# A change to a kernel

A Trainium2 kernel in raw Bass for eight cores. Each change is traced through the code before it is run; then its result is given, and at the end why.

## The inputs

From the reference program:

~~~python
D_MODEL = 1024
BATCH = 1
SEQ = 2048
DEPTH = 1
MIX_WIDTH = D_MODEL
ATTN_WIDTH = MIX_WIDTH // 2
POOL_WIDTH = MIX_WIDTH - ATTN_WIDTH
DIFF_HEADS = 4
DIFF_HEAD_DIM = ATTN_WIDTH // (2 * DIFF_HEADS)
DIFF_V_DIM = 2 * DIFF_HEAD_DIM
POOL_WINDOWS = (2, 4, 8, 16)
POOL_GROUPS = len(POOL_WINDOWS)
POOL_GROUP_DIM = POOL_WIDTH // POOL_GROUPS
MEM_LEN = 256
CROSS_HEADS = 4
CROSS_HEAD_DIM = D_MODEL // CROSS_HEADS
D_FF = 4 * D_MODEL
ROPE_THETA = 10000.0
EPS = 1e-6
Q_BLOCK = 128
NEG_INF = -1e30
IN_COLS = 3 * ATTN_WIDTH + POOL_WIDTH
kernel_name = 'hymba_diffattn_pool_crossmem_layer'
_drawn_inputs = setup_inputs
def setup_inputs(seed: int = 0) -> dict:
    key = jax.random.key(seed)
    ks = jax.random.split(key, 24)
    L, D = DEPTH, D_MODEL
    return {
        'x': jax.random.normal(ks[0], (BATCH, SEQ, D), jnp.float32),
        'mem': jax.random.normal(ks[1], (BATCH, MEM_LEN, D), jnp.float32),
        'norm_mix_pre': _gain(ks[2], (L, D)),
        'w_in': _nrm(ks[3], (L, D, IN_COLS), D),
        'lambda_q1': 0.1 * jax.random.normal(ks[4], (L, DIFF_HEAD_DIM), jnp.float32),
        'lambda_k1': 0.1 * jax.random.normal(ks[5], (L, DIFF_HEAD_DIM), jnp.float32),
        'lambda_q2': 0.1 * jax.random.normal(ks[6], (L, DIFF_HEAD_DIM), jnp.float32),
        'lambda_k2': 0.1 * jax.random.normal(ks[7], (L, DIFF_HEAD_DIM), jnp.float32),
        'subln_gain': _gain(ks[8], (L, DIFF_V_DIM)),
        'pool_w': _nrm(ks[9], (L, POOL_GROUPS, POOL_GROUP_DIM, POOL_GROUP_DIM), POOL_GROUP_DIM),
        'pool_scale': 1.0 + 0.1 * jax.random.normal(ks[10], (L, POOL_WIDTH), jnp.float32),
        'w_out': _nrm(ks[11], (L, MIX_WIDTH, D), MIX_WIDTH),
        'norm_mix_post': _gain(ks[12], (L, D)),
        'norm_cross_pre': _gain(ks[13], (L, D)),
        'norm_mem': _gain(ks[14], (L, D)),
        'w_cq': _nrm(ks[15], (L, D, D), D),
        'w_ckv': _nrm(ks[16], (L, D, 2 * D), D),
        'w_co': _nrm(ks[17], (L, D, D), D),
        'norm_cross_post': _gain(ks[18], (L, D)),
        'norm_mlp_pre': _gain(ks[19], (L, D)),
        'w_up': _nrm(ks[20], (L, D, D_FF), D),
        'w_down': _nrm(ks[21], (L, D_FF, D), D_FF),
        'norm_mlp_post': _gain(ks[22], (L, D)),
    }
def setup_inputs(seed=0):
    import zlib
    import numpy as np
    out = dict(_drawn_inputs(seed))
    spreads = {}
    factors = {'lambda_k1': 3.617,
     'lambda_q2': 3.838,
     'subln_gain': 5.472,
     'norm_mix_post': 3.946,
     'norm_cross_pre': 4.543,
     'norm_mem': 3.268,
     'norm_cross_post': 47.537,
     'norm_mlp_pre': 56.551,
     'norm_mlp_post': 85.33}
    for name, (base, spread) in spreads.items():
        noise = np.random.default_rng([zlib.crc32(name.encode()), seed]).standard_normal(out[name].shape)
        drawn = base * np.exp(spread * noise) if base else spread * noise
        out[name] = __import__('jax').numpy.asarray(drawn.astype(out[name].dtype))
    for name, factor in factors.items():
        out[name] = (out[name] * factor).astype(out[name].dtype)
    return out
~~~

## The kernel

This version passes the check below. Parts that the changes do not touch are left out, as marked.

~~~python
from contextlib import ExitStack
import math
import numpy as np
import concourse.bass as bass
from concourse import mybir
F32 = mybir.dt.float32
F32R = mybir.dt.float32r
ALU = mybir.AluOpType
ACT = mybir.ActivationFunctionType
AX = mybir.AxisListType
CORES = 8
P = 128
D = 1024
S = 2048
KD = D // P
TILES = S // P
X_HALVES = (slice(0, KD // 2), slice(KD // 2, KD))
HEADS = 4
HD = 64
COMPS = 2 * HEADS
VD = 2 * HD
AW = HEADS * VD
GROUPS = 4
WINDOWS = (2, 4, 8, 16)
HALO = max(WINDOWS)
SPAN = HALO + P
OWN = 2 * SPAN
CH = 4
CHD = D // CH
MEM = 256
# ... lines 31 to 34 left out
BANK = 512
TOK = 2 * P
# ... lines 37 to 43 left out
STEPS = ([("ck", h) for h in range(CH)] + [("mix", n) for n in MIX_ORDER] + [("cv", 0), ("cv", 1)]
         + [("cq", h) for h in range(CH)] + [("cv", 2), ("cv", 3)] + [("co", n) for n in range(KD // 2)] + [("up", 0)]
         + [s for i in range(1, FFU) for s in (("up", i), ("down", i - 1))] + [("down", FFU - 1)])
# ... lines 47 to 53 stand in the diff
def raw_uses(j):
    return sum(raw_slot(i) == raw_slot(j) for i in range(j + 1))
def ring_slot(j):
    if j >= AT["up", 0]:
        return (j - AT["up", 0] - 1) % (RING + 1)
    if j < CH:
        return 3 if j % 2 else KEY_SLOT
    return j % RING
ROWS = [(h, r, c) for r in range(2) for h in range(HEADS) for c in range(2)]
ROW = {row: i for i, row in enumerate(ROWS)}
CHUNKS = (2, 4)
A_CHUNKS = 2 * HEADS * CHUNKS[0]
TOTAL_CHUNKS = A_CHUNKS + 2 * HEADS * CHUNKS[1]
AT_BANK, O_BANK = 6, 7
A_BANKS, FIRST_BANKS, B_BANKS = (3, 4, 5), (5, 0, 3, 4, O_BANK, AT_BANK, 2, 5, 0, 3, 4, 5), (0, 3, 4, 1, 5)
CHUNK_BANK = ([A_BANKS[n % len(A_BANKS)] for n in range(A_CHUNKS)] + list(FIRST_BANKS)
              + [B_BANKS[n % len(B_BANKS)] for n in range(TOTAL_CHUNKS - A_CHUNKS - len(FIRST_BANKS))])
VALUE_STEPS = [(h, r, n) for r in range(2) for h in range(HEADS) for n in range(CHUNKS[r])]
# ... lines 72 to 78 left out
def first_chunk(i):
    return sum(CHUNKS[r] for _, r, _ in ROWS[:i])
# ... lines 81 to 84 left out
def gap_after(t, what):
# ... lines 86 to 89 left out
    row = (h, 0, c) if h < HEADS else None
# ... lines 91 to 100 left out
def product(pe, out, w_hi, w_lo, x_hi, x_lo, start, stop):
    pe.matmul(out, w_hi, x_lo, start=start, stop=False)
    pe.matmul(out, w_hi, x_hi, start=False, stop=False)
    return pe.matmul(out, w_lo, x_hi, start=False, stop=stop)
# ... lines 105 to 114 left out
def build(nc, a, out):
    with ExitStack() as stack:
# ... lines 117 to 122 left out
        KEYS, VALUES, WORK, SIDE = (first + 4 * sum(sizes[:n]) for n in range(4))
# ... lines 124 to 169 left out
        o_n = [place(f"o_n{r}", SIDE, at, AW) for r, at in enumerate((7168, 8704))]
        o_junk = place("o_junk", SIDE, 9216, VD)
# ... lines 172 to 174 left out
        e0_b = [place(f"e0_b{b}", region, 0, 4, BANK) for b, region in enumerate((WORK, SIDE))]
        e1_b = place("e1_b", WORK, 2048, 4, BANK)
        aT_b = [place(f"aT_b{s}", SIDE, 6144 + BANK * s, 4, P) for s in range(2)]
        mem_raw = place("mem_raw", SIDE, 0, KD, MEM)
        mT_hi = place("mT_hi", WORK, 4096, KD, MEM, dtype=F32R)
# ... lines 180 to 186 stand in the diff
        ckT_hi = place("ckT_hi", KEYS, 0, KD, MEM, dtype=F32R)
        ckT_lo = place("ckT_lo", KEYS, 2048, KD, MEM, dtype=F32R)
        cv_hi = place("cv_hi", KEYS, 4096, MT, D, dtype=F32R)
        cv_lo = place("cv_lo", KEYS, 6144, MT, D, dtype=F32R)
# ... lines 191 to 196 left out
        cross_max, cross_shift, cross_sum, cross_inv = (shaped(at[:, n:n + 8], (2, CH)) for n in range(208, 240, 8))
# ... lines 198 to 202 left out
        hT_hi = place("hT_hi", SIDE, 7680, KD, TOK, dtype=F32R)
        hT_lo = place("hT_lo", SIDE, 11776, KD, TOK, dtype=F32R)
# ... lines 205 to 242 left out
        ps = stack.enter_context(nc.psum_tensor("banks", [P, 8, BANK], F32))
# ... lines 244 to 253 left out
        q_mm, u_mm, k_mm, v_mm = sem("q_mm"), sem("u_mm"), sem("k_mm"), sem("v_mm")
# ... lines 255 to 268 left out
        scores_mm, chunk_maxed, shift_done, exp_done = (sem("scores_mm"), sem("chunk_maxed"), sem("shift_done"),
                                                        sem("exp_done"))
# ... lines 271 to 276 left out
        ring_hi_done, ring_lo_done, step_mm, half_mm = (sem("ring_hi_done"), sem("ring_lo_done"), sem("step_mm"),
                                                        sem("half_mm"))
        ck_hi_done, ck_lo_done = sem("ck_hi_done"), sem("ck_lo_done")
# ... lines 280 to 285 left out
        xT_mm, hT_hi_done, hT_lo_done = sem("xT_mm"), sem("hT_hi_done"), sem("hT_lo_done")
# ... lines 287 to 296 left out
        U_BANK = (3, 4, 5, 6)
        Q_BANK = (6, 7)
        SPREAD_BANK = 7
        def k_bank(t):
            return {1: 5, TILES - 2: 3, TILES - 1: 4}.get(t, 0)
        def x_buffer(t):
            return 2 if t == TILES - 1 else t % 2
# ... lines 304 to 310 stand in the diff
        PT_BANK = ((6, 7), (0, 1))
        COT_BANK = (2, 3, 4, 5)
        def tall_bank(kind, n):
            return ps[:, TALL_BANK[kind][n % 4]]
        XT = [(norm, r, bank, range(n * KD // len(banks), (n + 1) * KD // len(banks)))
              for norm in range(2) for r, banks in enumerate(XT_BANK[norm]) for n, bank in enumerate(banks)]
        def xt_groups(norm, tile):
            return [(n, bank, ks) for n, (m, r, bank, ks) in enumerate(XT) if (m, r) == (norm, tile)]
# ... lines 319 to 331 left out
        with nc.Block() as block:
            @block.sync
            def _(sp):
                def w_load(what):
                    if what > W_V:
                        sp.wait_ge(w_lo_done, KD * (W_K + 1 if what == W_Q else W_Q + 1))
                    for n in range(KD // 2):
                        ks = slice(2 * n, 2 * n + 2)
                        sp.dma_start(w_raw[what][:, ks], a["w_in"][what][:, ks]).then_inc(w_in[n], 16)
# ... lines 341 to 343 left out
                def half_load(t, n):
                    ks = X_HALVES[n]
                    landed = (x_raw_1_in if t else x_raw_in) if n else x_half_in[t]
                    sp.dma_start(raw_rows(t)[:, ks], a["xT"][t][:, ks]).then_inc(landed, 16)
# ... lines 348 to 354 left out
                def row_load(what):
# ... lines 356 to 358 left out
                    rows = a["x" if what[0] == "key" else "mem"][what[1] * P:(what[1] + 1) * P, :]
                    sp.dma_start(x_row, rows).then_inc(x_row_in, 16)
# ... lines 361 to 374 left out
                for n in range(4):
                    ks = slice(2 * n, 2 * n + 2)
                    sp.dma_start(own_raw[:, ks], a["own_xT"][:, ks]).then_inc(own_in[n], 16)
# ... lines 378 to 407 left out
                    if ("mem", t - MEM_AFTER) in STAT:
                        row_load(("mem", t - MEM_AFTER))
                sp.wait_ge(x_lo_done, 2 * TILES)
# ... lines 411 to 423 stand in the diff
                    unit_load(j)
                sp.wait_ge(scores_mm, TOTAL_CHUNKS)
                sp.dma_start(x_own, a["own_x"].rearrange("(t p) n -> p t n", p=P)).then_inc(x_own_in, 16)
# ... lines 427 to 432 left out
                for j in range(8, AT["up", 0]):
                    unit_load(j)
                sp.wait_ge(step_mm, AT["cv", 2] + 1)
                sp.dma_start(gain_mlp_post, a["norm_mlp_post"].partition_broadcast(P)).then_inc(mlp_gain_in, 16)
                for j in range(AT["up", 0], len(STEPS)):
# ... lines 438 to 445 left out
            def _(pool):
# ... lines 447 to 491 left out
            def _(act):
# ... lines 493 to 504 left out
                def own_split(n):
                    ks = slice(2 * n, 2 * n + 2)
                    act.wait_ge(own_in[n], 16)
                    act.activation(own_hi[:, ks], own_raw[:, ks], ACT.Copy).then_inc(own_hi_done, 1)
# ... lines 509 to 514 left out
                def x_split_half(t, n):
                    ks = X_HALVES[n]
                    act.activation(x_hi[x_buffer(t)][:, ks], raw_rows(t)[:, ks], ACT.Copy).then_inc(x_hi_done, 1)
                def x_split(t):
# ... lines 519 to 521 left out
                    else:
                        act.wait_ge(v_mm, t - 1)
                    for n in range(2):
                        x_split_half(t, n)
                def q_high(r):
                    act.wait_ge(qT_mm, r + 1)
                    act.wait_ge(ms_done, STAT["own", 2] + 1)
                    for c in range(2):
                        source = by_block(ps[c * HD:(c + 1) * HD, Q_BANK[r]])
                        for half in (c, 1 - c):
                            done = act.activation(q1[r][half * HD:(half + 1) * HD, c], source,
                                                  ACT.Copy, scale=HD ** -0.5)
                    done.then_inc(q_hi_done, 1)
                def k_high(t):
                    act.wait_ge(kT_mm, t + 1)
                    for c in range(2):
                        part = slice(c * HD, (c + 1) * HD)
                        done = act.activation(kst[part, c:COMPS:2, t], by_block(ps[part, 2]), ACT.Copy)
                    done.then_inc(k_hi_done, 1)
                def value_copy(step):
                    n = VS[step]
                    act.wait_ge(aT_mm, n + 1)
# ... lines 544 to 550 stand in the diff
                    if c == 0 and h >= 2:
                        act.wait_ge(aT_mm, VS[h - 2, r, CHUNKS[r] - 1] + 1)
                    if c == 1 and h:
                        act.wait_ge(combined, combines_after(h - 1, r, CHUNKS[r] - 1))
                    if (h, r) == (0, 1):
# ... lines 556 to 562 stand in the diff
                                       ).then_inc(exp_done, 1)
                def v_copy(t):
                    act.wait_ge(v_mm, t + 1)
# ... lines 566 to 568 left out
                def m_high(n):
                    ks = slice(n * 4, n * 4 + 4)
                    act.wait_ge(m_normed, n * 4 + 4)
                    act.wait_ge(k_mm, TILES)
                    act.activation(mT_hi[:, ks], mem_raw[:, ks], ACT.Copy).then_inc(mT_hi_done, 1)
# ... lines 574 to 578 left out
                def gap(t, what):
                    row, moved, _ = gap_after(t, what)
                    if moved:
                        value_copy(moved)
                    if row:
                        exps(row)
                def o_copy(h):
                    act.wait_ge(value_mm, VS[h, 1, 3] + 1)
                    act.activation(o_n[1][:, h * VD:(h + 1) * VD], ps[:, O_BANK, :VD], ACT.Copy).then_inc(o_copied, 1)
                    act.wait_ge(o_copied, h + 2)
                    o_squares(1, h)
                def tall_high(kind, n, dst, done, scale=1.0):
                    act.wait_ge(step_mm, AT[kind, n] + 1)
                    act.activation(dst, tall_bank(kind, n), ACT.Copy, scale=scale).then_inc(done, 1)
# ... lines 593 to 599 stand in the diff
                        act.wait_ge(scores_mm, first_chunk(ROW[j - 2, 1, 1] + 1))
                    elif j == CH + 2:
                        act.wait_ge(combined, combines_after(HEADS - 1, 1, 3))
                        act.wait_ge(aT_mm, VS[2, 1, 3] + 1)
                    else:
                        act.wait_ge(step_mm, j - RING + (j < AT["up", 0]))
                    act.activation(ring_hi[ring_slot(j)], raws[raw_slot(j)], ACT.Copy).then_inc(ring_hi_done, 1)
# ... lines 607 to 622 left out
                for t in range(TAIL):
# ... lines 624 to 630 left out
                    if t == U_AFTER + 4:
                        act.wait_ge(y_mm, 1)
                        for g in range(GROUPS):
                            done = act.activation(y_hi[:, g], ps[:, 6 + g // 2, g % 2 * TOK:(g % 2 + 1) * TOK],
                                                  ACT.Copy, scale=pool_scale[:, g:g + 1])
                        done.then_inc(y_hi_done, 1)
# ... lines 637 to 690 left out
                k_high(TILES - 1)
                m_high(1)
                v_copy(TILES - 3)
# ... lines 694 to 729 stand in the diff
                        o_copy(HEADS - 1)
                for r in range(2):
                    act.wait_ge(oT_mm, r + 1)
# ... lines 733 to 745 left out
                def hT_high(norm, r, gain):
                    for n, bank, ks in xt_groups(norm, r):
                        act.wait_ge(xT_mm, n + 1)
# ... lines 749 to 755 stand in the diff
                                   ACT.Copy).then_inc(cv_hi_done, 1)
                def pT_high(r):
                    for j in range(2):
# ... lines 759 to 761 left out
                split(8)
                z_square("mix_z", 0, "mix", 0, z_mix)
                split(9)
                z_square("mix_z", 1, "mix", 0, z_mix)
                split(10)
# ... lines 767 to 769 left out
                split(11)
                split(12)
# ... lines 772 to 802 left out
                act.activation(up_rows, ps[:, UP_ROWS_BANK], ACT.Copy).then_inc(up_rows_copied, 1)
                for s in range(AT["up", 0], len(STEPS)):
                    kind, n = STEPS[s]
                    if kind == "up":
                        act.wait_ge(step_mm, s + 1)
                        if n >= 2:
                            act.wait_ge(sq_done, n - 1)
                        act.activation(relu[n % 2], tall_bank("up", n), ACT.Relu).then_inc(relu_done, 1)
                        act.wait_ge(sq_done, n + 1)
                        if n >= 4:
                            act.wait_ge(step_mm, AT["down", n - 4] + 1)
# ... lines 814 to 824 left out
            def _(dve):
# ... lines 826 to 830 left out
                def own_low(n):
                    ks = slice(2 * n, 2 * n + 2)
# ... lines 833 to 835 left out
                def x_low_half(t, n):
                    ks = X_HALVES[n]
# ... lines 838 to 863 left out
                def q_low(r):
                    dve.wait_ge(q_hi_done, r + 1)
                    dve.wait_ge(q2_zeroed, 2)
                    for c in range(2):
                        part = slice(c * HD, (c + 1) * HD)
                        done = dve.scalar_tensor_tensor(q2[r][part, c], by_block(ps[part, Q_BANK[r]]), HD ** -0.5,
                                                        f32(q1[r][part, c]), ALU.mult, ALU.subtract)
                    done.then_inc(q_lo_done, 1)
                def k_low(t):
                    dve.wait_ge(k_hi_done, t + 1)
                    for c in range(2):
                        part, other = slice(c * HD, (c + 1) * HD), slice((1 - c) * HD, (2 - c) * HD)
                        done = dve.tensor_tensor(kst[other, c:COMPS:2, t], by_block(ps[part, 2]),
                                                 f32(kst[part, c:COMPS:2, t]), ALU.subtract)
                    done.then_inc(k_lo_done, 1)
                def u_scale():
                    dve.wait_ge(u_mm, 1)
                    dve.wait_ge(spread_copied, 1)
                    for g in range(GROUPS):
                        done = dve.tensor_tensor(u_a[:, g].rearrange("p r n -> p (r n)"), ps[:, U_BANK[g], :OWN],
                                                 own_rstd_b, ALU.mult)
                    done.then_inc(u_scaled, 1)
# ... lines 886 to 894 left out
                def pool_means():
                    dve.wait_ge(window_step, GROUPS + 1)
                    dve.wait_ge(pool_in, 32)
                    for n, buffer in enumerate((u_b, u_a)):
                        own = buffer[:, n:GROUPS:2, :, HALO:]
                        for r in range(2):
                            done = dve.tensor_tensor(own[:, :, r], own[:, :, r], inv_count[:, n:GROUPS:2, r], ALU.mult)
                        done.then_inc(pooled_step, 1)
                    dve.wait_ge(pooled_step, 2)
                    for n, buffer in enumerate((u_b, u_a)):
                        for r in range(2):
                            mine = pooled[:, n:GROUPS:2, r]
                            done = dve.tensor_tensor(mine, buffer[:, n:GROUPS:2, r, HALO:], mine, ALU.subtract)
                    done.then_inc(pooled_step, 1)
# ... lines 909 to 912 left out
                def row_max(row, ns=None):
                    _, r, _ = row
                    i = ROW[row]
                    at, n_chunks = first_chunk(i), CHUNKS[r]
                    for n in ns or range(n_chunks):
                        dve.wait_ge(scores_mm, at + n + 1)
                        scores = ps[:, CHUNK_BANK[at + n]]
                        m = n - (n_chunks - 2)
                        if m < 0:
                            dve.tensor_reduce(chunk_max[:, i, n:n + 1], scores, AX.X, ALU.max).then_inc(chunk_maxed, 1)
                        else:
                            dve.tensor_tensor_reduce(scores, scores, mask[:, m * BANK:(m + 1) * BANK], op0=ALU.add,
                                                     op1=ALU.max, scale=1.0, scalar=-3e38,
                                                     accum_out=chunk_max[:, i, n:n + 1]).then_inc(chunk_maxed, 1)
                    if n < n_chunks - 1:
                        return
                    dve.wait_ge(chunk_maxed, at + n_chunks)
                    dve.tensor_reduce(minus_max[:, i:i + 1], chunk_max[:, i, :n_chunks], AX.X, ALU.max, negate=True
                                      ).then_inc(shift_done, 1)
                def combine(h, r):
                    at = 3 * (HEADS * r + h)
                    dve.wait_ge(exp_done, first_chunk(ROW[h, r, 1] + 1))
                    dve.tensor_reduce(sums[:, r, h], part_sum[:, 2 * h + r, :, :CHUNKS[r]], AX.X, ALU.add
                                      ).then_inc(factor_step, 1)
                    dve.wait_ge(factor_step, at + 1)
                    dve.reciprocal(inverse[:, r, h:h + 1], sums[:, r, h, 1:2]).then_inc(factor_step, 1)
                    dve.wait_ge(factor_step, at + 2)
                    dve.tensor_scalar(factor[:, r, h:h + 1], inverse[:, r, h:h + 1], sums[:, r, h, 0:1], minus_lam[:],
                                      ALU.mult, ALU.mult).then_inc(factor_step, 1)
                    dve.wait_ge(factor_step, at + 3)
                    for n in range(0, CHUNKS[r], 2):
                        mine = e_pair(e0(h, r), r, n)
                        dve.scalar_tensor_tensor(mine, e_pair(e1(r), r, n), factor[:, r, h:h + 1], mine,
                                                 ALU.mult, ALU.add).then_inc(combined, 1)
# ... lines 947 to 950 left out
                def m_norm(ks):
                    for k in ks:
                        dve.scalar_tensor_tensor(mem_raw[:, k], mem_raw[:, k], gain_mem[:, k:k + 1], mem_rstd_b,
                                                 ALU.mult, ALU.mult).then_inc(m_normed, 1)
                def gap(t, what):
                    row, _, _ = gap_after(t, what)
# ... lines 957 to 962 left out
                def normed(n):
                    return (0, slice(0, HEADS), 0) if n == 1 else (1, slice(n - 2, n - 1), n - 1)
                def o_mean_square(r, heads, at):
                    l0 = sums[:, r, heads, 0]
                    dve.scalar_tensor_tensor(o_eps[:, r, heads], l0, EPS, l0, ALU.mult, ALU.mult).then_inc(o_mean_step, 1)
                    dve.wait_ge(o_mean_step, 2 * at + 1)
                    dve.wait_ge(o_sq_done, HEADS * r + heads.stop)
                    dve.scalar_tensor_tensor(o_mean[:, r, heads], o_sq[:, r, heads], 1.0 / VD, o_eps[:, r, heads],
                                             ALU.mult, ALU.add).then_inc(o_mean_step, 1)
                def o_gain(r, heads, at):
                    dve.wait_ge(o_rstd_done, at + 1)
                    for h in range(heads.start, heads.stop):
                        mine = o_n[r][:, h * VD:(h + 1) * VD]
                        done = dve.scalar_tensor_tensor(mine, mine, o_rstd[:, r, h:h + 1], sub_gain[:], ALU.mult, ALU.mult)
                    done.then_inc(o_normed, 1)
# ... lines 978 to 986 left out
                for t in range(TAIL):
# ... lines 988 to 1003 left out
                    if t == U_AFTER + 4:
                        dve.wait_ge(y_hi_done, 1)
                        for g in range(GROUPS):
                            done = dve.scalar_tensor_tensor(
                                y_lo[:, g], ps[:, 6 + g // 2, g % 2 * TOK:(g % 2 + 1) * TOK], pool_scale[:, g:g + 1],
                                f32(y_hi[:, g]), ALU.mult, ALU.subtract)
                        done.then_inc(y_lo_done, 1)
# ... lines 1011 to 1045 left out
                def mem_low(n):
                    ks = slice(n * 4, n * 4 + 4)
                    dve.wait_ge(mT_hi_done, n + 1)
                    dve.tensor_tensor(mT_lo[:, ks], mem_raw[:, ks], f32(mT_hi[:, ks]), ALU.subtract).then_inc(mT_lo_done, 1)
                x_low(TILES - 2)
                rotate_key(TILES - 3)
                k_low(TILES - 4)
                x_low(TILES - 1)
                for n in range(MT):
# ... lines 1055 to 1068 stand in the diff
                mem_low(0)
                row_max((0, 1, 1), (3,))
                mem_low(1)
                combine(0, 1)
                def low(j):
                    dve.wait_ge(ring_hi_done, j + 1)
                    dve.tensor_tensor(ring_lo[ring_slot(j)], raws[raw_slot(j)], f32(ring_hi[ring_slot(j)]), ALU.subtract
                                      ).then_inc(ring_lo_done, 1)
                def tall_low(kind, n, dst, hi, hi_done, done, scale=1.0):
                    dve.wait_ge(hi_done, n + 1)
                    dve.scalar_tensor_tensor(dst, tall_bank(kind, n).rearrange("p (d s) -> p d s", d=2), scale, f32(hi),
# ... lines 1080 to 1104 stand in the diff
                    o_mean_square(*normed(n))
                    o_gain(*normed(n))
                    low(n + 1)
                low(7)
                for r in range(2):
                    dve.wait_ge(oT_hi_done, r + 1)
                    rows = slice(r * P, (r + 1) * P)
                    dve.tensor_tensor(oT_lo[:, :, rows], by_block(ps[:, OT_BANK[r]]), f32(oT_hi[:, :, rows]), ALU.subtract
                                      ).then_inc(oT_lo_done, 1)
                def add_normed(r, nth, kind, norm, gain, z, scale=1.0, between=None):
                    stat = STAT[norm, r]
                    halves = [slice(half * BANK, (half + 1) * BANK) for half in range(2)]
                    for half, cols in enumerate(halves):
# ... lines 1118 to 1123 left out
                        if between is not None and not half:
                            low(between)
                    dve.wait_ge(rstd_done, stat + 1)
                    for half, cols in enumerate(halves):
                        dve.wait_ge(z_scaled, 4 * nth + 2 * r + half + 1)
# ... lines 1129 to 1141 stand in the diff
                    dve.tensor_tensor(cv_lo[:, :, cols], tall_bank("cv", n).rearrange("p (m c) -> p m c", m=MT),
                                      f32(cv_hi[:, :, cols]), ALU.subtract).then_inc(cv_lo_done, 1)
                def pT_low(r):
# ... lines 1145 to 1149 left out
                low(8)
                dve.wait_ge(post_gain_in, 16)
                dve.wait_ge(x_own_in, 16)
                for r in range(2):
                    add_normed(r, 0, "mix", "mix_z", gain_mix_post, z_mix)
                    if r == 0:
                        low(9)
                low(10)
# ... lines 1158 to 1177 left out
                for r in range(2):
                    dve.wait_ge(cross_exp, CH * (r + 1))
# ... lines 1180 to 1200 left out
                for s in range(AT["up", 0], len(STEPS)):
                    kind, n = STEPS[s]
                    if kind == "up":
# ... lines 1204 to 1206 left out
                        dve.tensor_tensor(squared[n % 2], relu[n % 2], tall_bank("up", n), ALU.mult).then_inc(sq_done, 1)
# ... lines 1208 to 1219 left out
            def _(pe):
                def project(t, what, bank, done, ks=range(KD)):
# ... lines 1222 to 1228 left out
                    if ks[-1] == KD - 1:
                        last.then_inc(done, 1)
                def keys(t):
                    if t < TILES - 2:
                        pe.wait_ge(rope_done, ROTATION["k", t - 1 if t > 2 else 0] + 1)
                    else:
                        pe.wait_ge(exp_done, A_CHUNKS)
# ... lines 1236 to 1240 left out
                def queries():
                    for k in range(KD):
                        pe.wait_ge(own_lo_done, k // 2 + 1)
                        pe.wait_ge(w_lo_done, KD * W_Q + k + 1)
                        for r in range(2):
                            rows = slice(r * SPAN + HALO, (r + 1) * SPAN)
# ... lines 1247 to 1278 left out
                def scores(row, ns=None):
                    h, r, c = row
                    i = ROW[row]
                    for n in ns or range(CHUNKS[r]):
                        at = first_chunk(i) + n
                        bank, before = CHUNK_BANK[at], chunk_before(at)
                        if before is not None:
                            pe.wait_ge(exp_done, before + 1)
                        if i == ROW[0, 1, 0]:
                            pe.wait_ge(k_lo_done, 4 * n + 4)
                        keys = kst[:, 2 * h + c, 4 * n:4 * n + 4]
                        pe.matmul(ps[:, bank], q1[r][:, c, h], keys, start=True, stop=False)
                        pe.matmul(ps[:, bank], q2[r][:, c, h], keys, start=False, stop=True).then_inc(scores_mm, 1)
# ... lines 1292 to 1310 left out
                def gap(t, what):
                    row, moved, used = gap_after(t, what)
# ... lines 1313 to 1324 left out
                for t in range(TAIL):
# ... lines 1326 to 1346 left out
                    if t == U_AFTER + 3:
                        pe.wait_ge(pw_lo_done, 1)
                        pe.wait_ge(d_lo_done, 1)
                        for g in range(GROUPS):
                            last = product(pe, ps[:, 6 + g // 2, g % 2 * TOK:(g % 2 + 1) * TOK], pw_hi[:, g], pw_lo[:, g],
# ... lines 1352 to 1363 left out
                gap(TAIL, W_V)
                pe.wait_ge(diag_done, 3 + MT)
                pe.wait_ge(aT_copied, A_STEPS)
# ... lines 1367 to 1376 stand in the diff
                scores((0, 1, 0), (3,))
                pe.wait_ge(spread_copied, 2)
                pe.wait_ge(o_copied, 1)
                scores((0, 1, 1), range(3))
                vals(TILES - 2, range(3))
                scores((0, 1, 1), (3,))
                vals(TILES - 2, range(3, KD))
                scores((1, 1, 0))
# ... lines 1385 to 1390 left out
                def tall(kind, n, x_hi, x_lo, amid={}):
                    hi, lo = unit(AT[kind, n], KD)
# ... lines 1393 to 1399 left out
                    last.then_inc(step_mm, 1)
                def wide_half(kind, n, r, half, x_hi, x_lo, k0, start, stop):
                    hi, lo = unit(AT[kind, n], 2)
                    rows, cols = slice(r * P, (r + 1) * P), slice(half * BANK, (half + 1) * BANK)
# ... lines 1404 to 1407 left out
                def wide(kind, n, x_hi, x_lo, k0, start):
# ... lines 1409 to 1411 left out
                    last.then_inc(step_mm, 1)
                def by_halves(r, units):
                    return [(r, n, half) for half in range(2) for n in units]
                def close(kind, units, steps, operands):
                    for r, n, half in steps:
# ... lines 1417 to 1419 left out
                        elif r and half:
                            last.then_inc(step_mm, 1)
                def transpose_rows(norm, r, count_unit=False):
                    for _, bank, ks in xt_groups(norm, r):
                        pe.wait_ge(x_new, 4 * norm + 2 * r + ks[-1] // 4 + 1)
                        for i, k in enumerate(ks):
                            last = pe.transpose(ps[:, bank, i * P:(i + 1) * P], x_own[:, r, k * P:(k + 1) * P], ident[:])
                            if count_unit and k == 0:
                                last.then_inc(step_mm, 1)
                        last.then_inc(xT_mm, 1)
                def differences(h, ns):
                    for n in ns:
                        step = (h, 1, n)
# ... lines 1433 to 1460 stand in the diff
                    last.then_inc(oT_mm, 1)
                wide("mix", MIX_ORDER[1], y_hi, y_lo, MIX_ORDER[1] % 2 * 2, False)
                pe.wait_ge(oT_lo_done, 2)
                for r in range(2):
                    close("mix", MIX_ORDER[2:], by_halves(r, MIX_ORDER[2:]), lambda n: (oT_hi, oT_lo, n % 2 * 2))
                def memory_values(n, tiles=range(MT)):
                    hi, lo = unit(AT["cv", n], KD)
                    for m in tiles:
                        rows = slice(m * P, (m + 1) * P)
                        for k in range(KD):
                            last = product(pe, tall_bank("cv", n)[:, m * CHD:(m + 1) * CHD], mT_hi[:, k, rows],
                                           mT_lo[:, k, rows], hi[:, k], lo[:, k], start=(k == 0), stop=(k == KD - 1))
                            if n == 0 and m == 0 and k == 0:
                                last.then_inc(step_mm, 1)
                    if m == MT - 1:
                        last.then_inc(step_mm, 1)
                pe.wait_ge(aT_copied, len(VALUE_STEPS))
                pe.wait_ge(o_copied, HEADS + 1)
                memory_values(0)
# ... lines 1480 to 1486 stand in the diff
                    tall("cq", h, hT_hi, hT_lo)
                for r in range(2):
                    rows = slice(r * P, (r + 1) * P)
                    for h in range(CH):
                        if r == 0:
                            pe.wait_ge(cq_lo_done, h + 1)
                        for d in range(2):
                            k = 2 * h + d
                            last = product(pe, ps[:, 2 * r + h // 2, h % 2 * MEM:(h % 2 + 1) * MEM], cqT_hi[:, k, rows],
                                           cqT_lo[:, k, rows], ckT_hi[:, k], ckT_lo[:, k], start=(d == 0), stop=(d == 1))
# ... lines 1497 to 1507 left out
                for n in range(4):
                    pe.wait_ge(cv_lo_done, n + 1)
                    for i in range(2):
                        k = 2 * n + i
                        cols = slice(k * P, (k + 1) * P)
                        for m in range(MT):
                            last = product(pe, ps[:, COT_BANK[n], i * TOK:(i + 1) * TOK], cv_hi[:, m, cols], cv_lo[:, m, cols],
                                           pT_hi[:, n * MT + m], pT_lo[:, n * MT + m], start=(m == 0), stop=(m == MT - 1))
                    last.then_inc(coT_mm, 1)
                for r in range(2):
                    for n in range(2):
# ... lines 1519 to 1522 left out
                        if r:
                            last.then_inc(step_mm, 1)
                    pe.wait_ge(coT_lo_done, 4)
                    if r:
                        transpose_rows(1, 0)
                    close("co", (2, 3), by_halves(r, (2, 3)), lambda n: (coT_hi, coT_lo, 2 * n))
# ... lines 1529 to 1539 stand in the diff
                    for i in range(2):
                        for r in range(2):
                            last = pe.transpose(tall_bank("up", 0)[:, i * TOK + r * P:i * TOK + (r + 1) * P],
                                                up_rows[:, r * TOK + i * P:r * TOK + (i + 1) * P], ident[:])
                    last.then_inc(step_mm, 1)
# ... lines 1545 to 1547 left out
                for s in range(AT["up", 1], len(STEPS) - 2):
                    kind, n = STEPS[s]
                    if kind == "up":
                        if n >= 4:
                            pe.wait_ge(sq_done, n - 3)
                        tall("up", n, hT_hi, hT_lo, {(0, KD // 2): up_rows_transpose} if n == 1 else {})
# ... lines 1554 to 1579 left out
def kernel(**inputs):
# ... lines 1581 to 1602 left out
    for core in range(CORES):
# ... lines 1604 to 1623 left out
    rows = [results.results[core]["out_rows"] for core in range(CORES)]
    return _np.concatenate([r[:P] for r in rows] + [r[P:] for r in rows]).reshape(1, S, D)
~~~

## The check

Each version is built for the chip and then run in the instruction-level simulator with its race detector on. The run must end, and the outputs must be finite and agree with the reference within bounds. A version can fail by a data race, a semaphore race, a deadlock, NaN or inf, wrong values, a read of memory that it has not written, or a refusal by the build. The simulator fills memory that was never written with NaN and refuses most reads of bytes that still belong to an earlier tile. The race detector takes semaphore waits and drains, with what follows from them, as order. Queue order serves between TensorE's matmuls and transposes, except in the row-tile case below; on another engine it does not order a compute instruction's write after an earlier compute instruction's read, whatever the distance. It also counts as data races, when nothing orders them, two engines on one PSUM bank and 32-partition quadrant, reads included; two matmuls from different row tiles of one tiling mode into one bank and quadrant; and two Pool instructions in which different Q7 cores both read or both write the same 16 partitions, the cores being counted from each operand's start partition. A wait on an engine's compute instruction covers its earlier compute instructions. Most reads of SBUF or PSUM bytes last written under another tensor's name are refused, padding included.

## Change 1, to the kernel above

~~~diff
--- before.py
+++ after.py
@@ -47,7 +47,7 @@
 AT = {step: s for s, step in enumerate(STEPS)}
 RING = 4
 RAWS = 3
-EARLY_RAWS = (2, 3, 2, 3, 2, 3)
+EARLY_RAWS = (2, 0, 2, 0, 1, 0, 3)
 KEY_SLOT = RING + 1
 def raw_slot(j):
     return EARLY_RAWS[j] if j < len(EARLY_RAWS) else j % RAWS
@@ -180,7 +180,7 @@
         mT_lo = place("mT_lo", WORK, 6144, KD, MEM, dtype=F32R)
         raws = [place(f"raws{s}", *at, UNIT) for s, at in
                 enumerate(((WORK, 8192), (WORK, 10240), (SIDE, 4096), (SIDE, 2048)))]
-        ring_place = ((KEYS, 8192), (KEYS, 12288), (WORK, 0), (WORK, 12288), (WORK, 4096), (WORK, 8192))
+        ring_place = ((KEYS, 8192), (KEYS, 12288), (WORK, 0), (WORK, 12288), (WORK, 4096), (SIDE, 2048))
         ring_hi = [place(f"ring_hi{s}", region, at, UNIT, dtype=F32R) for s, (region, at) in enumerate(ring_place)]
         ring_lo = [place(f"ring_lo{s}", region, at + UNIT, UNIT, dtype=F32R)
                    for s, (region, at) in enumerate(ring_place)]
@@ -304,7 +304,7 @@
         def v_bank(t):
             return 4 if t == 1 else 1
         WIDE_BANK = {"mix": (0, 4), "co": (6, 0), "down": (2, 4)}
-        TALL_BANK = {"ck": (2, 2, 2, 2), "cv": (6, 7, 4, 5), "cq": (4, 5, 6, 7), "up": (0, 1, 6, 7)}
+        TALL_BANK = {"ck": (2, 2, 2, 0), "cv": (6, 7, 4, 5), "cq": (4, 5, 6, 7), "up": (0, 1, 6, 7)}
         XT_BANK = (((2, 3), (0, 1)), ((2, 3), (4, 5, 6, 7)))
         OT_BANK = (2, 3)
         UP_ROWS_BANK = 2
@@ -411,13 +411,17 @@
                 sp.wait_ge(ms_done, NORM_STAT)
                 sp.dma_start(mem_raw, a["memT"]).then_inc(memT_in, 16)
                 def unit_load(j):
-                    if j <= 1:
-                        sp.wait_ge(v_mm, TILES - 2 + j)
-                    elif j <= 5:
+                    if j == 0:
+                        sp.wait_ge(v_mm, TILES - 2)
+                    elif j == 1:
+                        sp.wait_ge(v_mm, TILES)
+                    elif j == 2:
+                        sp.wait_ge(step_mm, 1)
+                    elif j == 6:
+                        sp.wait_ge(step_mm, CH - 1)
+                    elif j < 6 and j != HEADS:
                         sp.wait_ge(ring_lo_done, j - 1)
-                    elif j <= 7:
-                        sp.wait_ge(step_mm, CH - 1)
-                    else:
+                    elif j > 6:
                         sp.wait_ge(ring_lo_done, j - RAWS + 1)
                     sp.dma_start(raws[raw_slot(j)], a["stream"][j]).then_inc(raw_in[raw_slot(j)], 16)
                 for j in range(5):
@@ -544,7 +548,7 @@
                     if n >= 2:
                         act.wait_ge(value_mm, n - 1)
                     act.activation(aT(step), by_block(ps[:, AT_BANK]), ACT.Copy).then_inc(aT_copied, 1)
-                def exps(row):
+                def exps(row, ns=None):
                     h, r, c = row
                     i = ROW[row]
                     act.wait_ge(shift_done, i + 1)
@@ -556,7 +560,7 @@
                         act.wait_ge(k_mm, TILES)
                     if (h, r, c) == (1, 1, 0):
                         act.wait_ge(mT_lo_done, 2)
-                    for n in range(CHUNKS[r]):
+                    for n in ns or range(CHUNKS[r]):
                         bank = CHUNK_BANK[first_chunk(i) + n]
                         act.activation(e_chunk(e0(h, r) if c == 0 else e1(r), r, n), by_block(ps[:, bank]), ACT.Exp,
                                        bias=minus_max[:, i:i + 1], accum_out=part_sum[:, 2 * h + r, c, n:n + 1]
@@ -593,7 +597,7 @@
                 def split(j):
                     act.wait_ge(raw_in[raw_slot(j)], 16 * raw_uses(j))
                     if j <= 1:
-                        act.wait_ge(v_mm, TILES)
+                        act.wait_ge(v_mm, TILES - 1 + j)
                     elif j < CH:
                         act.wait_ge(step_mm, j - 1)
                     elif j < CH + 2:
@@ -694,36 +698,39 @@
                 exps((0, 1, 0))
                 exps((0, 1, 1))
                 v_copy(TILES - 2)
+                split(0)
                 value_copy((0, 1, 0))
-                exps((1, 1, 0))
+                exps((1, 1, 0), (0, 1))
                 value_copy((0, 1, 1))
+                exps((1, 1, 0), (2,))
+                value_copy((0, 1, 2))
                 v_copy(TILES - 1)
-                split(0)
-                value_copy((0, 1, 2))
+                exps((1, 1, 0), (3,))
                 value_copy((0, 1, 3))
-                exps((1, 1, 1))
                 act.wait_ge(o_copied, 1)
                 for head in range(HEADS):
                     o_squares(0, head)
+                exps((1, 1, 1))
                 split(1)
                 tall_high("ck", 0, ckT_hi[:, :2], ck_hi_done)
-                for h in range(2, HEADS + 1):
-                    if h == HEADS:
-                        split(HEADS)
-                        tall_high("ck", h - 1, ckT_hi[:, 2 * h - 2:2 * h], ck_hi_done)
+                for h in range(2, HEADS):
                     value_copy((h - 1, 1, 0))
                     o_copy(h - 2)
                     value_copy((h - 1, 1, 1))
-                    if h < HEADS:
-                        exps((h, 1, 0))
-                        if h == HEADS - 1:
-                            split(h)
-                        exps((h, 1, 1))
-                        if h < HEADS - 1:
-                            split(h)
-                        tall_high("ck", h - 1, ckT_hi[:, 2 * h - 2:2 * h], ck_hi_done)
+                    exps((h, 1, 0), (0,))
                     value_copy((h - 1, 1, 2))
+                    exps((h, 1, 0), (1,))
                     value_copy((h - 1, 1, 3))
+                    exps((h, 1, 0), (2, 3))
+                    split(h)
+                    exps((h, 1, 1))
+                    tall_high("ck", h - 1, ckT_hi[:, 2 * h - 2:2 * h], ck_hi_done)
+                split(HEADS)
+                tall_high("ck", HEADS - 1, ckT_hi[:, 2 * HEADS - 2:], ck_hi_done)
+                value_copy((HEADS - 1, 1, 0))
+                o_copy(HEADS - 2)
+                for n in range(1, CHUNKS[1]):
+                    value_copy((HEADS - 1, 1, n))
                 for j in range(HEADS + 1, HEADS + 4):
                     split(j)
                     if j == HEADS + 1:
@@ -749,7 +756,7 @@
                         for i, k in enumerate(ks):
                             done = act.activation(hT_hi[:, k, r * P:(r + 1) * P], ps[:, bank, i * P:(i + 1) * P], ACT.Copy,
                                                   scale=gain[:, k:k + 1])
-                        done.then_inc(hT_hi_done, 1)
+                            done.then_inc(hT_hi_done, 1)
                 def cv_high(n):
                     act.wait_ge(step_mm, AT["cv", n] + 1)
                     act.activation(cv_hi[:, :, n * CHD:(n + 1) * CHD], tall_bank("cv", n).rearrange("p (m c) -> p m c", m=MT),
@@ -1055,14 +1062,12 @@
                     diagonal(mem_diag[:, n], STAT["mem", n])
                 rotate_key(TILES - 2)
                 k_low(TILES - 3)
-                row_max((0, 1, 0), range(2))
                 dve.wait_ge(memT_in, 16)
                 dve.wait_ge(spread_copied, 2)
-                m_norm(range(KD // 2))
+                m_norm(range(KD))
                 rotate_key(TILES - 1)
                 k_low(TILES - 2)
-                row_max((0, 1, 0), (2,))
-                m_norm(range(KD // 2, KD))
+                row_max((0, 1, 0), range(3))
                 k_low(TILES - 1)
                 row_max((0, 1, 0), (3,))
                 row_max((0, 1, 1), range(3))
@@ -1080,25 +1085,21 @@
                                              ALU.mult, ALU.subtract).then_inc(done, 1)
                 def ck_low(h):
                     tall_low("ck", h, ckT_lo[:, 2 * h:2 * h + 2], ckT_hi[:, 2 * h:2 * h + 2], ck_hi_done, ck_lo_done)
-                row_max((1, 1, 0))
-                row_max((1, 1, 1))
-                low(0)
-                combine(1, 1)
-                o_mean_square(*normed(1))
-                o_gain(*normed(1))
-                low(1)
-                ck_low(0)
-                for h in range(2, HEADS):
+                for h in range(1, HEADS):
                     row_max((h, 1, 0))
-                    o_mean_square(*normed(h))
+                    low(h - 1)
+                    if h >= 2:
+                        ck_low(h - 2)
+                    if h >= 2:
+                        o_mean_square(*normed(h))
                     row_max((h, 1, 1))
-                    o_gain(*normed(h))
+                    if h == 1:
+                        o_mean_square(*normed(h))
                     if h == HEADS - 1:
                         low(h)
                     combine(h, 1)
-                    if h < HEADS - 1:
-                        low(h)
-                    ck_low(h - 1)
+                    o_gain(*normed(h))
+                ck_low(HEADS - 2)
                 low(HEADS)
                 ck_low(HEADS - 1)
                 for n in range(HEADS, HEADS + 2):
@@ -1129,13 +1130,13 @@
                         dve.scalar_tensor_tensor(x_own[:, r, cols], z[:, r, cols], rstd[:, stat:stat + 1], x_own[:, r, cols],
                                                  ALU.mult, ALU.add).then_inc(x_new, 1)
                 def hT_low(norm, r, gain):
-                    for n, bank, ks in xt_groups(norm, r):
-                        dve.wait_ge(hT_hi_done, n + 1)
+                    for _, bank, ks in xt_groups(norm, r):
                         for i, k in enumerate(ks):
+                            dve.wait_ge(hT_hi_done, (2 * norm + r) * KD + k + 1)
                             at = (slice(None), k, slice(r * P, (r + 1) * P))
                             done = dve.scalar_tensor_tensor(hT_lo[at], ps[:, bank, i * P:(i + 1) * P], gain[:, k:k + 1],
                                                             f32(hT_hi[at]), ALU.mult, ALU.subtract)
-                        done.then_inc(hT_lo_done, 1)
+                            done.then_inc(hT_lo_done, 1)
                 def cv_low(n):
                     dve.wait_ge(cv_hi_done, n + 1)
                     cols = slice(n * CHD, (n + 1) * CHD)
@@ -1367,10 +1368,9 @@
                 for n in range(MT):
                     last = pe.matmul(ps[:, AT_BANK, n * P:(n + 1) * P], ones[:], mem_diag[:, n], start=True, stop=True)
                 last.then_inc(spread_mm, 1)
-                scores((0, 1, 0), range(2))
                 keys(TILES - 1)
                 k_transpose(TILES - 2)
-                scores((0, 1, 0), (2,))
+                scores((0, 1, 0), range(3))
                 vals(TILES - 3, first)
                 k_transpose(TILES - 1)
                 vals(TILES - 3, second)
@@ -1433,28 +1433,26 @@
                         transpose(step)
                         if VS[step] > A_STEPS:
                             values(VALUE_STEPS[VS[step] - 1])
-                differences(0, (1,))
+                differences(0, (1, 2, 3))
                 pe.wait_ge(v_copied, TILES)
                 scores((1, 1, 1))
-                differences(0, (2, 3))
                 pe.wait_ge(mT_lo_done, 2)
                 pe.wait_ge(exp_done, first_chunk(ROW[0, 1, 1] + 1))
                 tall("ck", 0, mT_hi, mT_lo)
                 for h in range(2, HEADS):
                     scores((h, 1, 0))
-                    differences(h - 1, (0, 1))
+                    differences(h - 1, range(CHUNKS[1]))
                     scores((h, 1, 1))
                     pe.wait_ge(ck_lo_done, h - 1)
                     tall("ck", h - 1, mT_hi, mT_lo)
-                    differences(h - 1, (2, 3))
-                pe.wait_ge(ck_lo_done, HEADS - 1)
+                pe.wait_ge(exp_done, first_chunk(ROW[HEADS - 1, 1, 1]))
                 tall("ck", HEADS - 1, mT_hi, mT_lo)
                 differences(HEADS - 1, range(CHUNKS[1]))
                 values(VALUE_STEPS[-1])
                 pe.wait_ge(exp_done, TOTAL_CHUNKS)
+                pe.wait_ge(ck_lo_done, CH)
                 wide("mix", MIX_ORDER[0], y_hi, y_lo, MIX_ORDER[0] % 2 * 2, True)
                 pe.wait_ge(o_normed, HEADS + 1)
-                pe.wait_ge(ck_lo_done, CH)
                 for r in range(2):
                     for h in range(HEADS):
                         last = pe.transpose(ps[:, OT_BANK[r], h * P:(h + 1) * P], o_n[r][:, h * VD:(h + 1) * VD], ident[:])
@@ -1480,7 +1478,7 @@
                 for r in range(2):
                     transpose_rows(0, r)
                 memory_values(1)
-                pe.wait_ge(hT_lo_done, 4)
+                pe.wait_ge(hT_lo_done, 2 * KD)
                 for h in range(CH):
                     if h == 2:
                         pe.wait_ge(cv_lo_done, 2)
@@ -1529,11 +1527,10 @@
                 def up_rows_of(r):
                     hi, lo = unit(AT["up", 0], KD)
                     rows, part = slice(r * P, (r + 1) * P), slice(r * TOK, (r + 1) * TOK)
-                    for n, _, ks in xt_groups(1, r):
-                        pe.wait_ge(hT_lo_done, n + 1)
-                        for k in ks:
-                            last = product(pe, ps[:, UP_ROWS_BANK, part], hT_hi[:, k, rows], hT_lo[:, k, rows], hi[:, k],
-                                           lo[:, k], start=(k == 0), stop=(k == KD - 1))
+                    for k in range(KD):
+                        pe.wait_ge(hT_lo_done, (2 + r) * KD + k + 1)
+                        last = product(pe, ps[:, UP_ROWS_BANK, part], hT_hi[:, k, rows], hT_lo[:, k, rows], hi[:, k],
+                                       lo[:, k], start=(k == 0), stop=(k == KD - 1))
                     return last
                 def up_rows_transpose():
                     pe.wait_ge(up_rows_copied, 1)
~~~

### Trace

1. Hunks in order.
- `EARLY_RAWS`: raw slots for j=0..6 become 2,0,2,0,1,0,3.
- `ring_place[5]`: moves from WORK 8192 to SIDE 2048.
- `TALL_BANK["ck"][3]`: bank 2 becomes bank 0.
- `unit_load`: new waits on v_mm, step_mm and ring_lo_done.
- `exps`: gains `ns`.
- `split`: v_mm threshold becomes TILES-1+j.
- ScalarE order: `split(0)` is earlier, the `exps` of (h,1,0) are interleaved with value copies, and the last head is unrolled.
- `hT_high`/`hT_low`: hT_hi_done and hT_lo_done are counted per k instead of per bank group.
- VectorE: m_norm merged, row_max regrouped, head loop reordered.
- PE: scores regrouped, differences merged, ck 3 waits on exp_done, ck_lo_done CH moved up, `hT_lo_done` 4 becomes 2*KD, `up_rows_of` waits per k.

2. Raw slots against ring slot 5. Taking UNIT as 2048 columns, which the placements fit, `ring_hi[5]` is SIDE 2048..4096 and `ring_lo[5]` is SIDE 4096..6144. The latter is `raws[2]` exactly. Does `low(0)` destroy its input? It computes `ring_lo[5] = raws[2] - ring_hi[5]` elementwise at equal addresses, so each element is read before it is replaced. Unit 2 reloads `raws[2]` only after `sp.wait_ge(step_mm, 1)`, when ck 0 has read `ring_lo[5]`. `split(2)` waits step_mm 1 as well. Unit 6 in `raws[3]` (SIDE 2048) waits step_mm 3, after ck 2 has read slot 5. Unit 8 in `raws[2]` follows on the same issuer. Those are ordered.

3. Raw reuse. Slot 0 holds j=1,3,5: j=3 waits ring_lo_done 2 and j=5 waits ring_lo_done 4, each after the previous `low`. Slot 1 holds j=4,7: j=7 waits ring_lo_done 5, which is `low(4)`. `raw_uses(7)`=2, so the wait is 32, and both loads exist. WORK 8192 is first loaded after v_mm TILES. `split(0)` at v_mm 15 writes SIDE 2048, which the old unit 1 DMA overwrote at that same count. The loads in lines 427 to 432 are left out, so what else shares `raws[3]` later cannot be checked.

4. Bank 0 for ck 3. The chunks after the first 28 take banks 0,3,4,1,5 in turn, so chunks 28, 33, 38 and 43 are in bank 0. Chunk 43 is the last of row (3,1,0). `pe.wait_ge(exp_done, first_chunk(ROW[HEADS - 1, 1, 1]))` is 44, so chunk 43 has been read by VectorE and then by ScalarE. The next writer of bank 0 is `wide("mix", ...)`, now behind `pe.wait_ge(ck_lo_done, CH)`. ck 1 and ck 2 in bank 2 wait ck_lo_done 1 and 2. No conflict arises there.

5. Can the new order deadlock? Head 1: PE transposes steps 9, 10, 11 before waiting v_copied 16. ScalarE copies 8, 9, 10, then does `v_copy(15)`, then exp chunk 27, then copy 11. Copy 11 needs aT_mm 12, already issued by PE before its wait. Head 2: chunk 39 waits exp 35, given by `exps((2,1,0),(2,3))`, whose preceding copies need only `differences(1, ...)`. VectorE's `o_mean_square(normed(2))` waits o_sq_done 5, from `o_copy(0)` after transpose 12, which needs only `combine(1,1)`. Head 3: ck 3 needs `low(3)`, which needs `split(3)` and row_max(3,1,1), both ahead of ck 3. No cycle shows in the printed lines.

6. Score regrouping. `scores((0,1,0), range(3))` comes after `k_transpose(14)`. VectorE does `k_low(14)` and then row_max of the three chunks, and PE reaches `k_transpose(15)` after those scores without needing the maxima. m_norm over all eight needs memT and spread_copied 2 only. This closes.

7. Per-k counting in the transposed norm. `XT_BANK[0][0]` is (2,3), so k=0..3 of norm 0, tile 0 all lie in bank 2, at columns 0, 128, 256, 384. ScalarE runs `act.wait_ge(xT_mm, n + 1)` once, then four activations reading bank 2, each now with `done.then_inc(hT_hi_done, 1)`. VectorE runs `dve.wait_ge(hT_hi_done, (2 * norm + r) * KD + k + 1)`. For k=0 that is 1, met when ScalarE's first activation completes. It then reads `ps[:, 2, 0:128]` on all partitions. ScalarE's second activation reads `ps[:, 2, 128:256]`, with no wait against VectorE. Does anything order the two? VectorE's wait covers only activation k=0; the activations for k=1, 2, 3 are later, and no printed line makes ScalarE wait on hT_lo_done between them. The columns differ, but the Trainium skill's PSUM page says two engines on one bank and 32-partition quadrant collide, ScalarE read against VectorE read included, even at disjoint columns. Earlier, the increment stood after the whole bank's loop, so VectorE entered bank 2 only when ScalarE had left it. The check counts this pair as a data race.

8. Middle and last trips. Tile 1, norm 0 uses banks 0 and 1: k=4 has count 13, and VectorE reads bank 1 while ScalarE may read k=5 there. Norm 1, tile 1 has two k per bank: k=6 and k=7 share bank 7, count 31 against the activation for k=7. The fault recurs in every group.

9. `up_rows_of(0)`: `UP_ROWS_BANK = 2`, and norm 1, tile 0 transposes k=0..3 into bank 2. The product for k=0 now needs only hT_lo_done 17, and writes columns 0:256 of bank 2, where k=1 (columns 128:256) may still be unread by VectorE. Formerly the wait covered the whole group. The call and its surroundings (lines 1545 to 1547) are left out, so an earlier wait there may cover it; this stands as a possible second race.

10. Counts themselves: 2*KD=16 is right for both tiles of norm 0, and 32 for norm 1. Other waits on these semaphores in left-out lines are not judged.

11. Weighing. Steps 2 to 6 close on printed waits. Step 7 is a bank conflict with no ordering on any schedule, first met at norm 0, tile 0, k=0 against k=1, ahead of step 9. The values would be finite, and no wait goes unmet before it. The forecast is a data race reported between ScalarE's `hT_high` and VectorE's `hT_low` in PSUM bank 2.

Verdict before the run: it fails with a data race (chance of passing: 4 in 100).

### Result

The version failed with a data race.

~~~text
PsumBankConflict: PSUM bank conflict (core 0): DVE READ(banks) and the earlier Activation READ(banks) both use PSUM bank 2, partitions 0-31, and nothing orders them: the earlier instruction is Activation instruction #268 and engine DVE is only synchronized with Activation instructions through #265.
Prior Instruction I-1225 : ACT Activation out=[dt.float32r@hT_hi_190_set+768:[[2048, 128], [1, 128]]] in=[dt.float32@banks_set+1408:[[4096, 128], [1, 128]], 0, dt.float32@gain_cross_pre_set+3:[[8, 128], [1, 1]], 0] func=ActivationFunctionType.Copy  update:S[hT_hi_done]++1
Current Instruction I-2270 : DVE TensorScalarPtr wait:S[hT_hi_done]>=1 out=[dt.float32r@hT_lo_191_set:[[2048, 128], [1, 128]]] in=[dt.float32@banks_set+1024:[[4096, 128], [1, 128]], dt.float32@gain_cross_pre_set:[[8, 128], [1, 1]], dt.float32@hT_hi_190_set:[[2048, 128], [1, 128]]] op0=AluOpType.mult reverse0=False op1=AluOpType.subtract reverse1=False apply_transpose=False is_tensor_scalar_addr=False is_scalar_tensor_tensor=True is_tensor_tensor_scan=False negate_second_output=False  update:S[hT_lo_done]++1
~~~

## Trying a fix

Step 7 holds. Activation #268 reads `banks_set+1408`, k=3 in bank 2; I-2270 waits only `hT_hi_done>=1`, which covers Activation #265, k=0. VectorE must wait for each bank's last activation. The bank 2 hazard of step 9 needs the same care in `up_rows_of`.

~~~diff
--- before.py
+++ after.py
@@ -1132,6 +1132,6 @@
                 def hT_low(norm, r, gain):
                     for _, bank, ks in xt_groups(norm, r):
+                        dve.wait_ge(hT_hi_done, (2 * norm + r) * KD + ks[-1] + 1)
                         for i, k in enumerate(ks):
-                            dve.wait_ge(hT_hi_done, (2 * norm + r) * KD + k + 1)
                             at = (slice(None), k, slice(r * P, (r + 1) * P))
                             done = dve.scalar_tensor_tensor(hT_lo[at], ps[:, bank, i * P:(i + 1) * P], gain[:, k:k + 1],
@@ -1528,4 +1528,7 @@
                     hi, lo = unit(AT["up", 0], KD)
                     rows, part = slice(r * P, (r + 1) * P), slice(r * TOK, (r + 1) * TOK)
+                    for _, bank, ks in xt_groups(1, r):
+                        if bank == UP_ROWS_BANK:
+                            pe.wait_ge(hT_lo_done, (2 + r) * KD + ks[-1] + 1)
                     for k in range(KD):
                         pe.wait_ge(hT_lo_done, (2 + r) * KD + k + 1)
~~~

VectorE now enters a bank after ScalarE's last read there; the counts are 4, 8, 12, 16 for norm 0 and 20, 24, 26, 28, 30, 32 for norm 1. PE writes bank 2 only after `hT_lo_done` 20, while per-k increments and later per-k waits stay. Both engines walk k in the same order, so no cycle arises. The remaining risk is a later hidden fault or an unprinted wait on the old group counts. Chance of passing: 88 in 100.

The patched version passed the check.

The run confirms that the race is gone and that the counts agree in the simulator; the patched version was not run on a chip. The patch cures the fault. It gives up the overlap of the two engines inside one bank and the early start of the first three products of `up_rows_of(0)`. The intermediate `hT_hi_done` counts inside a bank now serve no printed wait. The hunk in `up_rows_of` was not tested alone, so its need is not proven.

## Why change 1 failed

The rule comes from the check and the Trainium skill's PSUM page: two engines on one bank and 32-partition quadrant conflict, reads included. Before the change the increment stood after the bank's k loop, so VectorE entered once ScalarE had left. `up_rows_of` likewise waited for the whole group.

A chip is at risk too: the page measures ScalarE-read against VectorE-read, on disjoint columns as well, raising `PSUM_COLLISION` and mostly giving wrong data when they overlap. Not run for this kernel.

The trace in hindsight. The forecast of a data race was right, and step 7 decided it.

Step 5 is false in "needs only `combine(1,1)`": PE's queue puts `tall("ck", 0, mT_hi, mT_lo)` and `scores((2, 1, 0))` first, so `low(0)` and `mT_lo_done` 2 are needed as well.

Step 11 is false in "Steps 2 to 6 close on printed waits": step 5's wait for exp 35 uses `chunk_before`, which is left out, and step 6 rests on unprinted `k_transpose` waits.

The patched version keeps the ring, bank and order changes, so the doubts of steps 2 to 6 are settled for the simulator. Step 9's second race was never shown by a run: the patched version waits for `hT_lo_done` 20, the whole of bank 2, before the first product. Whether a left-out wait already covered it stays open.

To carry over. When a semaphore shared by ScalarE and VectorE is changed from one count per PSUM bank to one per slice, check whether the producer still reads or writes other slices of that bank, in the same 32-partition quadrant, after the count. Disjoint columns and two reads do not make it safe.
